# A change to a kernel

A Trainium2 kernel in Tile. Each change is traced through the code before it is run; then its result is given, and at the end why.

## The reference

~~~python
import jax, jax.numpy as jnp
from jax import lax
import numpy as np
D_MODEL = 1024
BATCH = 1
SEQ = 512
DEPTH = 2
CHUNK = 64
N_EVEN = (DEPTH + 1) // 2
N_ODD = DEPTH // 2
EPS = 1e-6
POOL_WINDOWS = (2, 4, 8, 16)
POOL_GROUP = D_MODEL // 8
POOL_WIDTH = POOL_GROUP * len(POOL_WINDOWS)
SC_WIDTH = D_MODEL // 2
SC_GROUPS = 8
CONV_WIDTH = 3
AB_IN = POOL_WIDTH + 3 * SC_WIDTH
AB_OUT = POOL_WIDTH + SC_WIDTH
GLA_HEADS = 4
GLA_DK = D_MODEL // 2
GLA_DV = D_MODEL
GLA_HK = GLA_DK // GLA_HEADS
GLA_HV = GLA_DV // GLA_HEADS
GLA_RANK = 16
GLA_TAU = 16.0
GLA_IN = 2 * GLA_DK + 2 * GLA_DV + GLA_RANK
D_FF = 2816
kernel_name = "hybrid_pool_shortconv_gla_convffn"
def rmsnorm(x, g):
    xf = x.astype(jnp.float32)
    y = xf * lax.rsqrt(jnp.mean(xf * xf, axis=-1, keepdims=True) + EPS)
    return (y * g.astype(jnp.float32)).astype(x.dtype)
def causal_dwconv(u, w, b):
    k = w.shape[0]
    s = u.shape[1]
    up = jnp.pad(u, ((0, 0), (k - 1, 0), (0, 0)))
    y = b
    for i in range(k):
        y = y + up[:, i:i + s] * w[i]
    return y
def pool_mixer(u, w, b, scale):
    bsz, s, _ = u.shape
    t = jnp.arange(1, s + 1, dtype=jnp.float32)[None, :, None]
    uf = u.astype(jnp.float32)
    outs = []
    for gi, win in enumerate(POOL_WINDOWS):
        ug = uf[..., gi * POOL_GROUP:(gi + 1) * POOL_GROUP]
        c = jnp.cumsum(ug, axis=1)
        c_lag = jnp.pad(c, ((0, 0), (win, 0), (0, 0)))[:, :s]
        mean = (c - c_lag) / jnp.minimum(t, float(win))
        outs.append(mean - ug)
    p = jnp.stack(outs, axis=2).astype(u.dtype)
    y = jnp.einsum('bsgc,gcd->bsgd', p, w).reshape(bsz, s, POOL_WIDTH) + b
    return y * scale
def gla_mixer(h, w_g2, b_g, norm_g):
    bsz, s, _ = h.shape
    f32 = jnp.float32
    q, k, v, r, gl = jnp.split(h, [GLA_DK, 2 * GLA_DK, 2 * GLA_DK + GLA_DV, 2 * GLA_DK + 2 * GLA_DV], axis=-1)
    g = jax.nn.log_sigmoid((gl @ w_g2 + b_g).astype(f32)) / GLA_TAU
    n = s // CHUNK
    def heads(t, hd):
        return t.astype(f32).reshape(bsz, n, CHUNK, GLA_HEADS, hd).transpose(0, 3, 1, 2, 4)
    q = heads(q, GLA_HK) * (GLA_HK ** -0.5)
    k = heads(k, GLA_HK)
    v = heads(v, GLA_HV)
    bcum = jnp.cumsum(heads(g, GLA_HK), axis=3)
    b_last = bcum[:, :, :, -1:]
    q_in = q * jnp.exp(bcum)
    k_in = k * jnp.exp(-bcum)
    mask = jnp.tril(jnp.ones((CHUNK, CHUNK), dtype=bool))
    att = jnp.where(mask, jnp.einsum('bhnlk,bhnmk->bhnlm', q_in, k_in), 0.0)
    o_intra = jnp.einsum('bhnlm,bhnmv->bhnlv', att, v)
    kv = jnp.einsum('bhnlk,bhnlv->bhnkv', k * jnp.exp(b_last - bcum), v)
    decay = jnp.exp(b_last[:, :, :, 0])
    def step(state, inp):
        kv_n, d_n = inp
        return d_n[..., None] * state + kv_n, state
    init = jnp.zeros((bsz, GLA_HEADS, GLA_HK, GLA_HV), f32)
    _, states = lax.scan(step, init, (jnp.moveaxis(kv, 2, 0), jnp.moveaxis(decay, 2, 0)))
    states = jnp.moveaxis(states, 0, 2)
    o = o_intra + jnp.einsum('bhnlk,bhnkv->bhnlv', q_in, states)
    o = o.transpose(0, 2, 3, 1, 4).reshape(bsz, s, GLA_HEADS, GLA_HV)
    o = o * lax.rsqrt(jnp.mean(o * o, axis=-1, keepdims=True) + EPS) * norm_g.astype(f32)
    o = o.reshape(bsz, s, GLA_DV) * jax.nn.silu(r.astype(f32))
    return o.astype(h.dtype)
def conv_ffn(h, w_up, conv_w, conv_b, w_down):
    u, v = jnp.split(h @ w_up, 2, axis=-1)
    u = causal_dwconv(u, conv_w, conv_b)
    return (jax.nn.gelu(u, approximate=False) * v) @ w_down
def setup_inputs(seed: int = 0) -> dict:
    key = jax.random.key(seed)
    ks = jax.random.split(key, 24)
    nrm = jax.random.normal
    f = jnp.float32
    return {
        "x": nrm(ks[0], (BATCH, SEQ, D_MODEL), f),
        "mix_norm": 1.0 + 0.02 * nrm(ks[1], (DEPTH, D_MODEL), f),
        "ffn_norm": 1.0 + 0.02 * nrm(ks[2], (DEPTH, D_MODEL), f),
        "ab_w_in": nrm(ks[3], (N_EVEN, D_MODEL, AB_IN), f) * D_MODEL ** -0.5,
        "pool_w": nrm(ks[4], (N_EVEN, len(POOL_WINDOWS), POOL_GROUP, POOL_GROUP), f) * POOL_GROUP ** -0.5,
        "pool_b": 0.02 * nrm(ks[5], (N_EVEN, POOL_WIDTH), f),
        "pool_scale": 1.0 + 0.02 * nrm(ks[6], (N_EVEN, POOL_WIDTH), f),
        "sc_conv_w": nrm(ks[7], (N_EVEN, CONV_WIDTH, SC_WIDTH), f) * CONV_WIDTH ** -0.5,
        "sc_conv_b": 0.02 * nrm(ks[8], (N_EVEN, SC_WIDTH), f),
        "ab_w_out": nrm(ks[9], (N_EVEN, AB_OUT, D_MODEL), f) * AB_OUT ** -0.5,
        "gla_w_in": nrm(ks[10], (N_ODD, D_MODEL, GLA_IN), f) * D_MODEL ** -0.5,
        "gla_w_g2": nrm(ks[11], (N_ODD, GLA_RANK, GLA_DK), f) * GLA_RANK ** -0.5,
        "gla_b_g": 0.1 * nrm(ks[12], (N_ODD, GLA_DK), f),
        "gla_norm": 1.0 + 0.02 * nrm(ks[13], (N_ODD, GLA_HV), f),
        "gla_w_out": nrm(ks[14], (N_ODD, GLA_DV, D_MODEL), f) * GLA_DV ** -0.5,
        "ffn_w_up": nrm(ks[15], (DEPTH, D_MODEL, 2 * D_FF), f) * D_MODEL ** -0.5,
        "ffn_conv_w": nrm(ks[16], (DEPTH, CONV_WIDTH, D_FF), f) * CONV_WIDTH ** -0.5,
        "ffn_conv_b": 0.02 * nrm(ks[17], (DEPTH, D_FF), f),
        "ffn_w_down": nrm(ks[18], (DEPTH, D_FF, D_MODEL), f) * D_FF ** -0.5,
        "final_norm": 1.0 + 0.02 * nrm(ks[19], (D_MODEL,), f),
    }
def reference(x, mix_norm, ffn_norm, ab_w_in, pool_w, pool_b, pool_scale, sc_conv_w, sc_conv_b,
              ab_w_out, gla_w_in, gla_w_g2, gla_b_g, gla_norm, gla_w_out, ffn_w_up, ffn_conv_w,
              ffn_conv_b, ffn_w_down, final_norm):
    for l in range(DEPTH):
        hn = rmsnorm(x, mix_norm[l])
        i = l // 2
        if l % 2 == 0:
            h = hn @ ab_w_in[i]
            pu, sb, sc, sx = jnp.split(h, [POOL_WIDTH, POOL_WIDTH + SC_WIDTH, POOL_WIDTH + 2 * SC_WIDTH], axis=-1)
            ya = pool_mixer(pu, pool_w[i], pool_b[i], pool_scale[i])
            yb = sb * causal_dwconv(sc * sx, sc_conv_w[i], sc_conv_b[i])
            y = jnp.concatenate([ya, yb], axis=-1) @ ab_w_out[i]
        else:
            y = gla_mixer(hn @ gla_w_in[i], gla_w_g2[i], gla_b_g[i], gla_norm[i]) @ gla_w_out[i]
        x = x + y
        x = x + conv_ffn(rmsnorm(x, ffn_norm[l]), ffn_w_up[l], ffn_conv_w[l], ffn_conv_b[l], ffn_w_down[l])
    return rmsnorm(x, final_norm)
_drawn_inputs = setup_inputs
def setup_inputs(seed=0):
    import zlib
    import numpy as np
    out = dict(_drawn_inputs(seed))
    spreads = {}
    factors = {'ffn_norm': 2.883,
     'pool_b': 3.753,
     'pool_scale': 4.369,
     'sc_conv_b': 4.108,
     'gla_b_g': 3.266,
     'gla_norm': 6.956,
     'ffn_conv_b': 4.32,
     'final_norm': 2.848}
    for name, (base, spread) in spreads.items():
        noise = np.random.default_rng([zlib.crc32(name.encode()), seed]).standard_normal(out[name].shape)
        drawn = base * np.exp(spread * noise) if base else spread * noise
        out[name] = __import__('jax').numpy.asarray(drawn.astype(out[name].dtype))
    for name, factor in factors.items():
        out[name] = (out[name] * factor).astype(out[name].dtype)
    return out
~~~

## The kernel

This version passes the check below. Parts that the changes do not touch are left out, as marked.

~~~python
from contextlib import ExitStack
import concourse.bass as bass
import concourse.tile as tile
from concourse import mybir
from concourse._compat import with_exitstack
F32 = mybir.dt.float32
F32R = mybir.dt.float32r
I32 = mybir.dt.int32
RSQRT_BITS = float(0x5F3759DF)
AF = mybir.ActivationFunctionType
ALU = mybir.AluOpType
P = 128
T = 512
D = 1024
KD = D // P
DFF = 2816
NF = DFF // P
WINDOWS = (2, 4, 8, 16)
CHUNK = 64
NCH = T // CHUNK
NTT = T // P
HEADS = 4
EPS = 1e-6
VG = 1040
RANK = 16
STACK = 96
VG_COLS = (272, 256, 256, 256)
VG_K = ((3, 3, 2), (4, 4), (4, 4), (4, 4))
WBLK = 1024
# ... lines 30 to 36 stand in the diff
HK = KD // 2
QUARTER = HK * P
TILE_ORDER = (0, 4, 1, 5, 2, 6, 3, 7)
UNIT = 1.364
MM = 0.2272
PAIR = 7 * UNIT
PLAIN = 8 * UNIT
NORM = 0.46
PE_AT = {"p1": 0, "p2": 1, "p6": 3, "p5": 5, "p7": 6, "p4": 9, "p3": 11}
LEFT = {
    "p1": ("a1", 0), "p2": ("a1", 1), "p6": ("s2", 0), "p5": ("s31p", 1), "p7": ("s31p", 0), "p4": ("a2", 1),
    "p3": ("a2", 0),
}
# ... lines 50 to 63 stand in the diff
for _name, _w in (
    ("mix0", 8), ("mix1", 8), ("ffn0", 8), ("ffn1", 8), ("fin", 8),
    ("pool_b", 4), ("pool_scale", 4), ("sc_w", 12), ("sc_b", 4),
    ("b_g", 4), ("gnorm", 2),
    ("fw0", 66), ("fw1", 66), ("fb0", 22), ("fb1", 22),
):
    COLS[_name] = _n
    _n += _w
NCOLS = _n
@with_exitstack
def trunk_kernel(ctx, tc, xT, cols, w_first, w_lead, w_ab, w_pool, w_abo, w_vg, w_qk, w_r, w_g2, w_go, w_up, w_dn, w_ds, w_de, out):
    nc = tc.nc
    V, S, G, PE = nc.vector, nc.scalar, nc.gpsimd, nc.tensor
    cp = ctx.enter_context(tc.tile_pool(name="cp", bufs=1))
    big = ctx.enter_context(tc.tile_pool(name="big", bufs=NBIG))
    wp = ctx.enter_context(tc.tile_pool(name="wp", bufs=3))
    wsp = ctx.enter_context(tc.tile_pool(name="wsp", bufs=4))
    hp = ctx.enter_context(tc.tile_pool(name="hp", bufs=2))
    sp = ctx.enter_context(tc.tile_pool(name="sp", bufs=2))
    ps = ctx.enter_context(tc.tile_pool(name="ps", bufs=8, space=bass.MemoryType.PSUM))
# ... lines 84 to 86 left out
    def open_stage(name, bufs=NSIDE):
# ... lines 88 to 90 left out
        stage[name] = stage["stack"].enter_context(tc.tile_pool(name=name, bufs=bufs))
    def side(dt=F32, name="s"):
        return stage["side"].tile([P, T], dt, tag="s", name=name)
    open_stage("side")
    def half(name):
        return hp.tile([P, H], F32, tag="h", name=name)
    def bank(name="ps"):
        return ps.tile([P, T], F32, tag="ps", name=name)
# ... lines 99 to 109 left out
    def lead_load(k0, k1):
        raw = wp.tile([P, WBLK], F32, tag="raw", name="raw_lead")[:, : (k1 - k0) * T]
        src = w_lead[k0 - 1 : k1 - 1].rearrange("k p n -> p k n")
        nc.sync.dma_start(raw.rearrange("p (k n) -> p k n", n=T), src)
        lead.append((raw, k0, k1))
    def x_load(k):
        nc.sync.dma_start(x[k], xT[k * P : (k + 1) * P, :])
    first = wp.tile([P, WBLK], F32, tag="raw", name="raw_lead")[:, : T + KD]
# ... lines 118 to 151 left out
    G.memset(ident, 1.0)
    G.affine_select(ident, ident, [[-1, P]], ALU.is_equal, 0.0, base=0, channel_multiplier=1)
    inv = cp.tile([P, 16], F32, tag="inv", name="inv")
    for t in range(16):
        G.memset(inv[:, t : t + 1], 1.0 / (t + 1))
    def f32(ap):
        return ap.bitcast(F32)
    def split(hi, lo, src):
        S.activation(hi, src, AF.Copy)
        V.tensor_tensor(lo, src, f32(hi), ALU.subtract)
    def down_blocks():
        yield from ((j, k0, kt) for k0, kt in zip(DOWN_AT, DOWN_K) for j in range(4))
        yield from ((j, k0, kt) for j in range(4, KD) for k0, kt in zip(DOWN_AT, DOWN_K))
    def weight_order():
# ... lines 166 to 170 left out
        for l in range(2):
            for j, k0, kt in down_blocks():
                yield w_dn[l, j, :, k0 * P : (k0 + kt) * P], kt, P, SKEW * (l == 1 and j == KD - 1)
            if l == 0:
                off = 0
                for n, ks in zip(VG_COLS, VG_K):
                    for kt in ks:
# ... lines 178 to 186 left out
    def fetch_steps():
        src, kt, n, *skew = next(order)
# ... lines 189 to 191 left out
        raw = wp.tile([P, WBLK], F32, tag="raw", name="raw")[:, :m]
        loads.append(nc.sync.dma_start(raw, src).ins)
        parts = []
        def high():
            parts.append(wsp.tile([P, WPITCH], F32R, tag="hi", name="hi")[:, h0 : h0 + m])
            S.activation(parts[0], raw, AF.Copy)
        def low():
            parts.append(wsp.tile([P, WPITCH], F32R, tag="lo", name="lo")[:, h0 : h0 + m])
            V.tensor_tensor(parts[1], raw, f32(parts[0]), ALU.subtract)
            ready.append([t.rearrange("p (k n) -> p k n", k=kt) for t in parts])
        return high, low
    def fetch():
        high, low = fetch_steps()
# ... lines 205 to 251 left out
    def square_acc(k, acc, ts=slice(0, T)):
# ... lines 253 to 262 left out
        S.activation(y, ssum, AF.Abs_reciprocal_sqrt, bias=eps_t, scale=1.0 / width)
# ... lines 264 to 294 left out
    def sums(acc, c0=0, n=NTT):
# ... lines 296 to 299 left out
    def norm_rows(acc, first, second):
# ... lines 301 to 303 left out
        after(second, lambda: S.activation(rs, spread_small(y4, NTT), AF.Copy))
        return y4, rs
    def conv_steps(u, wname, bname, j, nj):
        acc = []
        def tap(i):
# ... lines 309 to 311 left out
            else:
                a = acc[0][:, i:]
                V.scalar_tensor_tensor(a, u[:, : T - i], col(wname, (2 - i) * nj + j), a, ALU.mult, ALU.add)
# ... lines 315 to 323 left out
    lo_t, hi_t = slice(0, H), slice(H, T)
    k1, k2 = range(HK), range(HK, KD)
    def mix_parts(i, gname, minus_gain):
        m = {}
        def scale():
            m["x"] = slot(name="xg")
            S.activation(m["x"], x[i], AF.Copy, scale=col(gname, i))
        def first_sum():
# ... lines 332 to 335 left out
            V.tensor_tensor(m["t"][0][:, lo_t], xg[:, lo_t], xg[:, hi_t], ALU.subtract)
        def sums():
            xg, x2 = m["x"], x[i + HK]
            first_sum()
            ta, tb = m["t"]
            gain, minus = col(gname, i + HK), minus_gain[:, i : i + 1]
            V.scalar_tensor_tensor(tb[:, lo_t], x2[:, hi_t], gain, ta[:, lo_t], ALU.mult, ALU.add)
            V.scalar_tensor_tensor(tb[:, hi_t], x2[:, lo_t], minus, tb[:, lo_t], ALU.mult, ALU.add)
            V.scalar_tensor_tensor(ta[:, hi_t], x2[:, hi_t], gain, xg[:, hi_t], ALU.mult, ALU.subtract)
        def high():
            m["h"] = {}
            for n in (1, 0):
                m["h"][n] = slot(F32R, "th")
                S.activation(m["h"][n], m["t"][n], AF.Copy)
        def low():
            parts = {}
            for n in (1, 0):
                lo = slot(F32R, "tl")
                V.tensor_tensor(lo, m["t"][n], f32(m["h"][n]), ALU.subtract)
                parts[n] = m["h"][n], lo
            return parts
        return scale, first_sum, sums, high, low
    def operands(mixed):
        def of_x(ks, ts):
            return [xh[k][:, ts] for k in ks], [xl[k][:, ts] for k in ks]
        def of_mix(n, ts):
            return [mixed[i][n][0][:, ts] for i in k1], [mixed[i][n][1][:, ts] for i in k1]
        return {
            "p1": lambda: of_x(k1, lo_t), "p2": lambda: of_x(k2, lo_t), "p3": lambda: of_x(k2, hi_t),
            "p5": lambda: of_mix(0, lo_t), "p7": lambda: of_mix(0, hi_t),
            "p6": lambda: of_mix(1, lo_t), "p4": lambda: of_mix(1, hi_t),
        }
    events = []
    def at(t, fn):
        events.append((t, len(events), fn))
    planned = (mybir.EngineType.PE, mybir.EngineType.DVE, mybir.EngineType.Activation)
    tail = {}
    def run_plan():
        steps = sorted(events, key=lambda e: e[:2])
        events.clear()
        with tc.manual_schedule(engines=set(planned)):
            for n, (_, _, fn) in enumerate(steps):
# ... lines 378 to 390 left out
    def seven_weights(src, base, pool, sums, behind=False, lead=None, later=0.0, begin=(26.0, 20.0, 15.4, 9.7), early=0.0):
        w = {}
        def load_sum():
            s31 = w["s31"] = stage[pool].tile([P, WBLK], F32, tag="sum", name="s31", bufs=sums)
            part = src[:, None, D : D + QUARTER].broadcast_to([P, 2, QUARTER])
            nc.sync.dma_start(s31.rearrange("p (a n) -> p a n", a=2), part)
        def add_sum():
            part = src.rearrange("p (a n) -> p a n", a=4)[:, 0:4:3, :]
            G.dma_start(w["s31"].rearrange("p (a n) -> p a n", a=2), part, accum_op=ALU.add)
        def load_left():
            w["raw", 0] = wp.tile([P, WBLK], F32, tag="raw", name="raw")
            nc.sync.dma_start(w["raw", 0], src[:, :D])
        def load_right():
            w["raw", 1] = wp.tile([P, WBLK], F32, tag="raw", name="raw")
            nc.sync.dma_start(w["raw", 1][:, QUARTER:], src[:, D + QUARTER :])
        def tiles(kind, wide):
            if wide:
                return wsp.tile([P, WPITCH], F32R, tag=kind, name=kind)[:, SKEW : SKEW + WBLK]
            tag, bufs = "s" + kind[0], 2 if pool == "up" else 1
            return stage[pool].tile([P, T + 64], F32R, tag=tag, name=tag, bufs=bufs)[:, SKEW : SKEW + T]
        def high(name, src, wide=True):
            h = tiles("hi", wide)
            S.activation(h, src(), AF.Copy)
            w[name] = (h, src)
        def low(name, wide=True):
            h, src = w[name]
            lo = tiles("lo", wide)
            V.tensor_tensor(lo, src(), f32(h), ALU.subtract)
            w[name] = (h, lo)
        def s2_sum():
            s2 = w["raw", 1][:, :QUARTER]
            V.scalar_tensor_tensor(
                s2, w["s31"][:, QUARTER:], -1.0, w["raw", 0][:, :QUARTER], ALU.mult, ALU.subtract
            )
        def s4_sum():
            s2 = w["raw", 1][:, :QUARTER]
            V.tensor_tensor(s2, w["raw", 0][:, QUARTER:], s2, ALU.subtract)
# ... lines 428 to 430 left out
        at(base - begin[0], queued_sum if behind else load_sum)
        at(base - begin[1], add_sum)
        steps = (
            (lambda: high("a1", lambda: w["raw", 0])), (lambda: low("a1")), (lambda: high("s31p", lambda: w["s31"])),
            s2_sum, (lambda: high("s2", lambda: w["raw", 1][:, :QUARTER], False)), (lambda: low("s2", False)),
            s4_sum, (lambda: high("a2", lambda: w["raw", 1])), (lambda: low("s31p")), (lambda: low("a2")),
        )
        when = (-6.75, -4.35, -2.7, -2.4, -1.65, -0.95, -0.3, 1.55, 1.5, 3.3)
# ... lines 439 to 445 stand in the diff
            when = ((-9.5, -7.6, 2.6, -8.3, -7.0, -6.0, -5.3, -4.5, 4.3, -2.6), (-3.9, -1.9, -1.2, -2.4, -1.65, -0.95, -0.3, 2.4, 1.5, 4.6))[lead]
        at(base - (18.0 if lead == 0 else begin[2]), load_left)
        at(base - (13.0 if lead == 0 else begin[3]), load_right)
        for n, (t, step) in enumerate(zip(when, steps)):
            at(base + t + ((0, 0, 1.2, 1.2, 0.6, 0.6)[lead or 0] if 3 <= n <= 6 else later if n == 0 else 0.0) - (early if n < 7 else 0.0), step)
# ... lines 451 to 477 stand in the diff
            b[out] = bank("st" + out)
        piece, side = LEFT[name]
# ... lines 480 to 487 stand in the diff
            for k in range(len(a)):
                PE.matmul(
                    b[out][:, ts], wt[k], a[k],
                    start=first and i == 0 and k == 0, stop=i == 2 and k == len(a) - 1,
                    skip_group_check=True,
                )
    def negated(gname, t):
        minus = sp.tile([P, HK], F32, tag="mg", name="minus_gain", bufs=1)
        at(t, lambda: V.tensor_scalar(minus, colt[:, COLS[gname] + HK : COLS[gname] + KD], -1.0, None, ALU.mult))
        return minus
    def mix_out(name, gname, acc, lead, fetched):
        mixed = [None] * HK
        tile = 3 * KD * MM
# ... lines 501 to 503 left out
        def part(n, ks, first, last):
            if first:
                o[n] = (bank(name), *ready.pop(0))
            out, h, lo = o[n]
            accumulate(out, h[:, ks, :], lo[:, ks, :], y_h[ks], y_l[ks], first, last, loose=True)
        for ks, first in ((slice(0, 6), True), (slice(6, KD), False)):
            for n in range(lead):
                at(t, lambda n=n, ks=ks, first=first: part(n, ks, first, not first))
                t += 3 * (ks.stop - ks.start) * MM
                ends[n] = t
        for n in range(lead, KD):
            at(t, lambda n=n: part(n, slice(0, KD), True, True))
# ... lines 516 to 520 left out
        parts = [mix_parts(i, gname, minus) for i in range(HK)]
        sq = {}
        def outputs(n, j, e):
            def low():
                V.scalar_tensor_tensor(xl[j], x[j], col(gname, j), f32(xh[j]), ALU.mult, ALU.subtract)
            def square():
                sq[n] = acc if n == 0 else slot(name="sq")
                S.activation(sq[n], x[j], AF.Square)
                if 0 < n < KD - 1 and n != 2:
                    G.dma_start(acc if n % 2 else sq[2], sq[n], accum_op=ALU.add)
            def add_square():
                V.tensor_tensor(acc, acc, sq[2], ALU.add)
                V.tensor_tensor(acc, acc, sq[n], ALU.add)
            at(e + 0.1, lambda: V.tensor_tensor(x[j], o[n][0], x[j], ALU.add))
            at(e + 0.9, lambda: S.activation(xh[j], x[j], AF.Copy, scale=col(gname, j)))
            if j < HK:
                at(e + 1.6, parts[j][0])
                at(e + 2.3, square)
                at(e + 1.8, low)
                at(e + 3.0, parts[j][1])
            else:
                _, _, sums, high, split_low = parts[j - HK]
                def done():
                    mixed[j - HK] = split_low()
                at(e + 1.0, sums)
                at(e + 1.9, low)
                at(e + 2.0, high)
# ... lines 548 to 551 left out
        for n, j in enumerate(TILE_ORDER):
            outputs(n, j, ends[n])
        return mixed
    def ffn(l, acc, mixed, finish, ahead, halves_last=False):
        rs, norm = norm_wide(acc, D)
        rhs = {}
        ms = [None] * NF
        def conv_at(j, base, q):
            def tap(i):
                if i == 0:
                    q["tap"] = conv_steps(q["u"], f"fw{l}", f"fb{l}", j, NF)
# ... lines 563 to 570 left out
        def seven(j, base):
# ... lines 572 to 577 left out
            def keep(dst):
                S.activation(dst, b["x"][:, :H], AF.Copy)
            def keep_p1():
                q["k"] = slot(name="kk")
                keep(q["k"][:, lo_t])
# ... lines 583 to 585 left out
            def u_high():
                q["u"] = slot(name="u")
                V.scalar_tensor_tensor(q["u"][:, hi_t], b["yz"][:, hi_t], -1.0, q["k3"], ALU.mult, ALU.subtract)
            def u_scaled():
                V.tensor_tensor(q["u"], q["u"], rs, ALU.mult)
            for name, out, first, ts in (
                ("p1", "x", True, lo_t), ("p2", "yz", True, lo_t), ("p6", "x", False, lo_t), ("p5", "yz", False, hi_t),
                ("p7", "x", False, lo_t), ("p4", "x", False, lo_t), ("p3", "yz", False, hi_t),
            ):
                apart = j in (0, NF - 1)
                if apart and name == "p3":
                    out, first = "w", True
                when = PE_AT_FIRST if j == 0 else PE_AT_LAST if j == NF - 1 else PE_AT
                t = base + when[name] * UNIT + (NORM if j == 0 and when[name] > 4 else 0.0)
                for i in range(3) if j == 0 and name in ("p2", "p3") else (None,):
                    wait = 1.5 * UNIT if (name, i) == ("p2", 2) else (i or 0) * UNIT / 3
                    at(t + wait, lambda a=(name, out, first, ts, i, j == 0 and name in ("p2", "p3")): product(*a))
            late = UNIT + NORM if j == 0 else 0.0
            at(base + 1.45, keep_p1)
            at(base + (5.1 if j == 0 else 5.5 if j < 6 else 6.05), lambda: keep(q["k"][:, hi_t]))
# ... lines 606 to 608 left out
            at(after + 4.1, lambda: S.activation(q["u"][:, lo_t], b["x"][:, :H], AF.Copy, scale=-1.0))
            at(after + 4.5, u_scaled)
            conv_at(j, after, q)
            at(after + 10.4, lambda: V.tensor_tensor(q["k"], b["yz"], q["k"], ALU.add))
            if apart:
                hi_k = lambda: q["k"][:, hi_t]
                at(after + 10.5, lambda: V.tensor_tensor(hi_k(), b["w"][:, hi_t], hi_k(), ALU.add))
# ... lines 616 to 624 left out
        def mix_m(i, t):
            def low_part():
                if i % 2 == 0:
                    mixed_m["b1", i // 2] = slot(F32R, "bh"), slot(F32R, "bl")
                h, lo = [b[:, i % 2 * H : i % 2 * H + H] for b in mixed_m["b1", i // 2]]
                mixed_m["p1", i] = h, lo
                split(h, lo, ms[DOWN_LEFT[i]][:, lo_t])
            def right_part():
                h, lo = slot(F32R, "bh"), slot(F32R, "bl")
                split(h, lo, ms[DOWN_RIGHT[i]])
                mixed_m["p2", i] = h[:, lo_t], lo[:, lo_t]
                mixed_m["p3", i] = h[:, hi_t], lo[:, hi_t]
            def sums():
                m1, m2 = ms[DOWN_LEFT[i]], ms[DOWN_RIGHT[i]]
                V.tensor_tensor(m1[:, lo_t], m1[:, lo_t], m1[:, hi_t], ALU.subtract)
                V.tensor_tensor(m1[:, hi_t], m2[:, hi_t], m1[:, hi_t], ALU.subtract)
                V.tensor_tensor(m2[:, hi_t], m1[:, lo_t], m2[:, hi_t], ALU.add)
                V.tensor_tensor(m2[:, lo_t], m2[:, hi_t], m2[:, lo_t], ALU.subtract)
            def ta_part():
                h, lo = (xh[i], xl[i]) if i < HK else (slot(F32R, "eh"), slot(F32R, "el"))
                split(h, lo, ms[DOWN_LEFT[i]])
                mixed_m["p5", i] = h[:, lo_t], lo[:, lo_t]
                mixed_m["p7", i] = h[:, hi_t], lo[:, hi_t]
            def tb_part():
                h, lo = (xh[HK + i], xl[HK + i]) if i < HK else (slot(F32R, "eh"), slot(F32R, "el"))
                split(h, lo, ms[DOWN_RIGHT[i]])
                mixed_m["p6", i] = h[:, hi_t], lo[:, hi_t]
                mixed_m["p4", i] = h[:, lo_t], lo[:, lo_t]
            at(t, low_part)
            at(t + 0.4, right_part)
            at(t + 1.1, sums)
            at(t + 3.4, ta_part)
            at(t + 4.0, tb_part)
        for t, part in zip((5.9, 6.3, 7.99 * UNIT, 11.5, 12.0, 12.7, 13.4, 14.1), norm):
            at(t, part)
        def gelu_table():
            ready_in = sp.tile([P, 1], F32, tag="warm", name="warm", bufs=1)
            S.activation(ready_in, f32(ones_r)[:, 0:1], AF.Gelu)
        at(16.9, gelu_table)
        seven(0, 0.0)
        base = 5 * UNIT
        for j in range(1, NF):
            seven(j, base)
            base += PAIR + NORM * (j == 1)
        base -= PAIR
        at(base + 5.6, lambda: open_stage("dn", NDOWN))
        for t in (5.8, 6.6, 8.0, 10.3, 10.9, 11.5, 14.5, 15.2, 16.4, 17.6, 18.3, 19.0):
            at(base + t, split_m)
        for i in range(HD):
            mix_m(i, base + 20.5 + 6.2 * i)
        o, late, ops = {}, {}, {}
        def down(j, k0, kt):
            h, lo = ready.pop(0)
            first = j not in o
            if j not in o:
                o[j] = bank("dn")
            accumulate(o[j], h, lo, mh[k0 : k0 + kt], ml[k0 : k0 + kt], first, k0 + kt == NPLAIN, loose=True)
        def down_half(half, k0, kt):
            if half == 0:
                late[k0] = ready.pop(0)
            h, lo = late[k0]
            ts = slice(half * H, half * H + H)
            if k0 == 0:
                o["half"] = bank("dn")
            accumulate(
                o["half"][:, :H], h, lo,
                [m[:, ts] for m in mh[k0 : k0 + kt]], [m[:, ts] for m in ml[k0 : k0 + kt]],
                k0 == 0, k0 + kt == NPLAIN, each=tick,
            )
        def down_seven(p, base):
# ... lines 695 to 717 stand in the diff
            at(base + 3 * DOWN_UNIT + 0.1, lambda: keep("kk", hi_t))
            at(base + 4 * DOWN_UNIT + 0.2, lambda: add_p5("kk"))
            at(base + 5 * DOWN_UNIT + 0.1, lambda: keep("uu", hi_t))
            at(base + 5 * DOWN_UNIT + 0.6, lambda: add_p5("uu"))
            at(base + 7 * DOWN_UNIT + 0.1, lambda: keep("uu", lo_t))
            return q
        def add_x(j, out, ts=slice(0, T)):
            V.tensor_tensor(out, out, rs[:, ts], ALU.mult)
            V.tensor_tensor(x[j][:, ts], out, x[j][:, ts], ALU.add)
        def add_left(p):
            kk = parts[p]["kk"]
            V.tensor_tensor(kk, o[2 * p], kk, ALU.add)
            add_x(2 * p, kk)
        def add_right(p):
            uu = parts[p]["uu"]
            V.tensor_tensor(uu, o[2 * p + 1], uu, ALU.subtract)
            add_x(2 * p + 1, uu)
        def early_right(p):
# ... lines 736 to 738 left out
            V.tensor_tensor(x[j], x[j], q["uu"], ALU.subtract)
        t = base + 9 * UNIT
        blocks = list(down_blocks())
        parts = {}
        def plain_down(j, n=None):
            nonlocal t
            while blocks and n != 0 and (blocks[0][0] == j or (j == 0 and blocks[0][0] < 4)):
                jj, k0, kt = blocks.pop(0)
                n = n and n - 1
                first = t < base + 9.5 * UNIT
                block(t - 16.0, t - (9.3 if first else 6.0), t - (7.0 if first else 4.5))
                if halves_last and jj == KD - 1:
                    at(t, lambda a=(0, k0, kt): down_half(*a))
                    t += 1.5 * kt * MM
                else:
                    at(t, lambda a=(jj, k0, kt): down(*a))
                    t += 3 * kt * MM
        def sevens(p):
            nonlocal t
            parts[p] = down_seven(p, t)
            t += 7 * DOWN_UNIT
        def done_left(p, late=0.0):
            at(t + late + 0.3, lambda: add_left(p))
            at(t + late + 2.3, lambda: finish(2 * p))
        def done_right(p, t):
# ... lines 764 to 776 stand in the diff
                for i in range(KD - 2):
                    at(t + 0.5 + 1.3 * i, lambda i=i: pre_split(i, "mix1"))
            plain_down(j, n)
        if halves_last:
            at(t, lambda: add_x(KD - 1, o["half"][:, :H], lo_t))
            at(t, lambda: finish(KD - 1, 0))
            for k0, kt in zip(DOWN_AT, DOWN_K):
                at(t, lambda a=(1, k0, kt): down_half(*a))
                t += 1.5 * kt * MM
            at(t, lambda: add_x(KD - 1, o["half"][:, :H], hi_t))
            at(t, lambda: finish(KD - 1, 1))
        else:
            done_right(HK - 1, t + 0.3)
# ... lines 790 to 793 left out
    pus = [bank("pu") for g in range(4)]
    parts = {}
    def lead_split(n):
        raw, k0, k1 = lead[n]
        hi = wsp.tile([P, WPITCH], F32R, tag="hi", name="hi_lead")[:, : (k1 - k0) * T]
        lo = wsp.tile([P, WPITCH], F32R, tag="lo", name="lo_lead")[:, : (k1 - k0) * T]
        if n < 2:
            for c in (slice(0, 2 * P), slice(2 * P, T)):
                V.tensor_copy(hi[:, c], raw[:, c])
            for c in (slice(0, 2 * P), slice(2 * P, T)):
                V.tensor_tensor(lo[:, c], raw[:, c], f32(hi[:, c]), ALU.subtract)
        else:
            split(hi, lo, raw)
        for k in range(k0, k1):
            parts[k] = [t[:, (k - k0) * T : (k - k0 + 1) * T] for t in (hi, lo)]
    def lead_x(k):
        S.activation(xh[k], x[k], AF.Copy, scale=gains[:, k : k + 1])
        V.scalar_tensor_tensor(xl[k], x[k], gains[:, k : k + 1], f32(xh[k]), ALU.mult, ALU.subtract)
    def lead_products(k):
        for i, (w, a) in enumerate(((0, xh), (1, xh), (0, xl))):
# ... lines 814 to 818 left out
    with tc.manual_schedule(engines=set(planned)):
# ... lines 820 to 838 left out
        rs, norm = norm_wide(acc, D)
# ... lines 840 to 842 left out
        first_pc = bank("pc")
# ... lines 844 to 851 left out
    def pool_front(g, win, pu):
# ... lines 853 to 855 left out
        while sh < win:
            nxt = slot(name="pt")
            S.activation(nxt[:, :sh], cur[:, :sh], AF.Copy)
            V.tensor_tensor(nxt[:, sh:], cur[:, sh:], cur[:, : T - sh], ALU.add)
            cur, sh = nxt, sh * 2
        p = side(name="pp")
        V.scalar_tensor_tensor(p, cur, 1.0 / win, u, ALU.mult, ALU.subtract)
        V.tensor_tensor(p[:, :win], cur[:, :win], inv[:, :win], ALU.mult)
        V.tensor_tensor(p[:, :win], p[:, :win], u[:, :win], ALU.subtract)
        ph = side(F32R, "ph")
        pl = side(F32R, "pl")
        split(ph, pl, p)
        after(3 + 2 * g, lambda: pool_back(g, ph, pl))
    def pool_back(g, ph, pl):
        o = bank("po")
# ... lines 871 to 874 left out
        V.tensor_scalar(ya, o, col("pool_b", g), col("pool_scale", g), ALU.add, ALU.mult)
        split(y_h[g], y_l[g], ya)
    pw_raw = wp.tile([P, WBLK], F32, tag="raw", name="raw_pw")[:, : 4 * P]
    pw_h, pw_l = side(F32R, "pwh"), side(F32R, "pwl")
# ... lines 879 to 882 left out
    for g, win in enumerate(WINDOWS):
# ... lines 884 to 908 left out
    G.memset(starts, 1.0)
# ... lines 910 to 914 left out
    G.affine_select(mask3, mask3, [[0, NTT], [1, P]], ALU.is_ge, 0.0, base=0, channel_multiplier=-1)
# ... lines 916 to 957 left out
        S.activation(e, e, AF.Exp, scale=-1.0)
    def log_gate2(h):
        e = heads[h]["e"]
        S.activation(e, e, AF.Ln, bias=1.0)
# ... lines 962 to 981 left out
        S.activation(bc, bc, AF.Exp, scale=1.0 / 16.0)
        S.activation(ek, ek, AF.Exp, scale=1.0 / 16.0)
# ... lines 984 to 989 left out
        h, lo = ready.pop(0)
# ... lines 991 to 1008 left out
    wide = [P, NTT, CHUNK]
# ... lines 1010 to 1113 left out
    def out_gate(h, e, t, split):
# ... lines 1115 to 1117 left out
        def high():
            y_h[i] = slot(F32R, "yh")
            S.activation(y_h[i], sil[i], AF.Copy)
        def low():
            y_l[i] = slot(F32R, "yl")
            V.tensor_tensor(y_l[i], sil[i], f32(y_h[i]), ALU.subtract)
# ... lines 1124 to 1126 left out
    def mix_in_plan(i, t):
        scale, _, sums, high, low = mix_parts(i, "mix1", minus_gain)
# ... lines 1129 to 1148 left out
    for b, (n, ks) in enumerate(zip(VG_COLS, VG_K)):
# ... lines 1150 to 1176 left out
    def pair(src, kind, h, between=None, early=0.0, begin=(26.0, 20.0, 15.4, 9.7), calm=None):
# ... lines 1178 to 1182 left out
        def product(name):
            if not pair_ops:
                pair_ops.update(operands(mixed))
            out, first, ts = {
# ... lines 1187 to 1198 left out
            V.tensor_tensor(q[left], b["yz"], q[left], ALU.add)
# ... lines 1200 to 1297 left out
    def last(j, half=None):
# ... lines 1299 to 1301 left out
        if half is None:
            square_acc(j, acc)
            S.activation(x[j], x[j], AF.Copy, scale=col("fin", j))
# ... lines 1305 to 1308 left out
        ts = slice(half * 256, half * 256 + 256)
        sq = slot(name="sq")[:, :256]
        S.activation(sq, x[j][:, ts], AF.Square)
        y2 = sp.tile([P, 2], F32, tag="y2", name="y2")
        b = []
        def part(i, t):
            if not b:
                b.append(bank("ss"))
# ... lines 1317 to 1321 left out
        def root():
            y = sp.tile([P, 2], F32, tag="v2", name="y")
            t = sp.tile([P, 2], F32, tag="t2", name="t")
            S.activation(y, b[0][:, :2], AF.Abs_reciprocal_sqrt, bias=eps_t, scale=1.0 / D)
            V.scalar_tensor_tensor(t, b[0][:, :2], D * EPS, y, ALU.add, ALU.mult)
            V.scalar_tensor_tensor(t, t, -0.5 / D, y, ALU.mult, ALU.mult)
            V.scalar_tensor_tensor(y2, t, 1.5, y, ALU.add, ALU.mult)
        if half == 0:
            S.activation(x[j][:, ts], x[j][:, ts], AF.Copy, scale=col("fin", j))
            def both():
                part(0, acc[:, ts])
# ... lines 1333 to 1341 left out
        V.tensor_scalar(xf, x[j][:, ts], col("fin", j), None, ALU.mult)
        scale_first((4, 6))
        to = [[bank("to") for e in range(2)] for c in range(2)]
        def turn(k):
            for c in range(2):
                at = ts.start + c * P
                src = xf[:, c * P : (c + 1) * P] if k == j else x[k][:, at : at + P]
                PE.transpose(to[c][k // 4][:, k % 4 * P : k % 4 * P + P], src, ident)
        for k in range(5):
            turn(k)
        part(0, acc[:, ts])
# ... lines 1353 to 1356 left out
        for c in range(2):
            res = [slot(name="res") for e in range(2)]
            S.activation(res[0], to[c][0], AF.Copy, scale=y2[:, c : c + 1])
# ... lines 1360 to 1363 left out
    def scale_first(ks):
        ts, b = slice(0, 256), tokens[0]
        for k in ks:
            o3 = x3[:, k : k + 2, ts]
            V.tensor_tensor(o3, o3, b[:, None, :256].broadcast_to([P, 2, 256]), ALU.mult)
            nc.sync.dma_start(first_out[k * P : (k + 2) * P, :].rearrange("(a p) t -> p a t", p=P), o3)
    ffn(1, acc, mixed, last, 0, True)
_OUTS = [((2, D, T // 2), "float32")]
def _blocks(w, n):
    k = w.shape[0] // P
    b = w.shape[1] // n
    return w.reshape(k, P, b, n).transpose(2, 1, 0, 3).reshape(b, P, k * n)
def kernel(**inputs):
    import numpy as np
    import concourse.bacc as _bacc
    from concourse.bass_utils import run_bass_kernel_spmd as _run
    a = {k: np.asarray(v) for k, v in inputs.items()}
    def chunks(v):
        return v.reshape(-1, P).T
# ... lines 1383 to 1390 left out
    vg = np.concatenate([gw[:, 1024:1280], gw[:, 3072:3088], gw[:, 1280:2048]], axis=1).reshape(KD, P, VG)
    parts, c0 = [], 0
    for n, ks in zip(VG_COLS, VG_K):
        k0 = 0
        for kt in ks:
            parts.append(vg[k0 : k0 + kt, :, c0 : c0 + n].transpose(1, 0, 2).reshape(P, kt * n))
# ... lines 1397 to 1402 left out
    for l in range(2):
        b = _blocks(a["ffn_w_up"][l], P)
        up.append(np.concatenate([b[NF:], b[:NF]], axis=2))
    host = {
# ... lines 1407 to 1409 left out
        "w_lead": a["ab_w_in"][0][P:, : 4 * P].reshape(KD - 1, P, 4 * P),
        "w_ab": _blocks(a["ab_w_in"][0][:, 4 * P :], P),
        "w_pool": a["pool_w"][0].transpose(1, 0, 2).reshape(P, 4 * P),
        "w_abo": _blocks(a["ab_w_out"][0], P),
        "w_vg": np.concatenate(parts, axis=1),
        "w_qk": np.concatenate([_blocks(gw[:, :512], P), _blocks(gw[:, 512:1024], P)], axis=2),
        "w_r": _blocks(gw[:, 2048:3072], P).reshape(HEADS, 2, P, D).transpose(0, 2, 1, 3).reshape(HEADS, P, 2 * D),
        "w_g2": g2,
        "w_go": _blocks(a["gla_w_out"][0], P),
        "w_up": np.stack(up),
        "w_dn": np.stack([_blocks(a["ffn_w_down"][l][: NPLAIN * P], P) for l in range(2)]),
        "w_ds": np.stack([
            _blocks(a["ffn_w_down"][l][NPLAIN * P : NPLAIN * P + D], P).reshape(HK, 2, P, D).transpose(0, 2, 1, 3).reshape(HK, P, 2 * D)
# ... lines 1423 to 1433 stand in the diff
        arrays[f"in_{name}"] = v
        args.append(nc.dram_tensor(f"in_{name}", v.shape, mybir.dt.from_np(v.dtype), kind="ExternalInput").ap())
    for i, (shape, dtype) in enumerate(_OUTS):
        dt = mybir.dt.from_np(np.dtype(dtype))
        args.append(nc.dram_tensor(f"out_{i}", shape, dt, kind="ExternalOutput").ap())
    with tile.TileContext(nc) as tc:
        trunk_kernel(tc, *args)
    r = _run(nc, [arrays], core_ids=[0])
    o = r.results[0]["out_0"]
    return np.concatenate([o[0].T, o[1].reshape(T // 2, D)])[None]
~~~

## The check

Each version is built for the chip and then run in the instruction-level simulator with its race detector on. The run must end, and the outputs must be finite and agree with the reference within bounds. A version can fail by a data race, a semaphore race, a deadlock, NaN or inf, wrong values, a read of memory that it has not written, or a refusal by the build. The simulator fills memory that was never written with NaN and refuses most reads of bytes that still belong to an earlier tile. Tile gives a tile its slot at its first write; tiles of one tag take their slots in the order in which the code first writes them, while other ready work may be reordered; a deadlock over slots is found when the kernel is built.

## Change 1, to the kernel above

~~~diff
--- before.py
+++ after.py
@@ -30,7 +30,7 @@
 WPITCH = WBLK + 64
 SKEW = 19
 VG_SKEW = 48
-NBIG = 45
+NBIG = 48
 NSIDE = 8
 AHEAD = 1
 H = T // 2
@@ -50,14 +50,15 @@
 DOWN_SEVEN = ("p1", "p2", "p6", "p5", "p7", "p3", "p4")
 PE_AT_FIRST = {"p1": 0, "p2": 1, "p3": 2, "p6": 3, "p5": 4, "p7": 7, "p4": 9}
 PE_AT_LAST = {"p1": 0, "p2": 1, "p6": 3, "p5": 5, "p7": 6, "p3": 7, "p4": 8}
-HD = HK + 1
+HD = HK + 2
 NPLAIN = NF - 2 * HD
-DOWN_K = (6, 6)
-DOWN_AT = (0, 6)
+DOWN_K = (5, 5)
+DOWN_AT = (0, 5)
+EXTRA = 2 * P
 DOWN_UNIT = UNIT * HD / HK
-EXTRA_AT = {"a1": 0, "s31p": 2, "s2": 4, "a2": 5}
-DOWN_LEFT = [NPLAIN + i for i in range(HK)] + [NF - 2]
-DOWN_RIGHT = [NPLAIN + HK + i for i in range(HK)] + [NF - 1]
+EXTRA_AT = {"a1": (0, 0), "s31p": (0, 2), "s2": (1, 0), "a2": (1, 1)}
+DOWN_LEFT = [NPLAIN + i for i in range(HK)] + [NF - 4, NF - 3]
+DOWN_RIGHT = [NPLAIN + HK + i for i in range(HK)] + [NF - 2, NF - 1]
 NDOWN = 6
 COLS = {}
 _n = 0
@@ -439,7 +440,7 @@
         if pool == "up":
             when = (*when[:7], *((2.2, 1.5, 4.4) if lead is not None else (0.4, 1.5, 3.3)))
         if pool == "dn":
-            when = (-4.0, -2.9, 0.1, -2.6, -2.0, -0.7, -0.1, 2.5, 1.4, 4.5)
+            when = (-4.0, -2.9, 1.0, -2.6, -2.0, -0.7, -0.1, 4.3, 2.8, 5.6)
         if pool == "gla":
             when = (-6.75, -4.35, -2.1, -1.6, -0.9, -0.2, 0.5, 4.4, 1.5, 5.3)
         if lead is not None and lead < 2:
@@ -451,27 +452,32 @@
         return w
     def extra_weights(src, base):
         e = {}
+        blocks = src.rearrange("p (a n) -> p a n", a=4)
         def load():
-            e["raw"] = wp.tile([P, WBLK], F32, tag="raw", name="raw_e")[:, : 7 * P]
-            nc.sync.dma_start(e["raw"][:, : 2 * P], src[:, : 2 * P])
-            e["r"] = e["raw"].rearrange("p (a n) -> p a n", n=P)
-            nc.sync.dma_start(e["r"][:, 2:4, :], src[:, None, 2 * P : 3 * P].broadcast_to([P, 2, P]))
-            nc.sync.dma_start(e["r"][:, 6, :], src[:, 3 * P :])
+            raw = e["raw"] = wp.tile([P, WBLK], F32, tag="raw", name="raw_e")
+            nc.sync.dma_start(raw[:, : 2 * EXTRA], src[:, : 2 * EXTRA])
+            e["s31"] = raw[:, 2 * EXTRA :].rearrange("p (a n) -> p a n", a=2)
+            nc.sync.dma_start(e["s31"], blocks[:, 2:3, :].broadcast_to([P, 2, EXTRA]))
+        def add_sum():
+            G.dma_start(e["s31"], blocks[:, 0:4:3, :], accum_op=ALU.add)
         def sums():
-            r = e["r"]
-            V.tensor_tensor(r[:, 2:4, :], r[:, 2:4, :], r[:, 0:7:6, :], ALU.add)
-            V.scalar_tensor_tensor(r[:, 4, :], r[:, 3, :], -1.0, r[:, 0, :], ALU.mult, ALU.subtract)
-            V.tensor_tensor(r[:, 5, :], r[:, 1, :], r[:, 4, :], ALU.subtract)
-        def high():
-            e["hi"] = wsp.tile([P, WPITCH], F32R, tag="hi", name="hi_e")[:, SKEW : SKEW + 7 * P]
-            S.activation(e["hi"], e["raw"], AF.Copy)
-        def low():
-            e["lo"] = wsp.tile([P, WPITCH], F32R, tag="lo", name="lo_e")[:, SKEW : SKEW + 7 * P]
-            V.tensor_tensor(e["lo"], e["raw"], f32(e["hi"]), ALU.subtract)
-        at(base - 12.0, load)
-        at(base - 7.0, sums)
-        at(base - 3.0, high)
-        at(base - 1.7, low)
+            r = e["raw"]
+            V.scalar_tensor_tensor(r[:, :EXTRA], r[:, 3 * EXTRA :], -1.0, r[:, :EXTRA], ALU.mult, ALU.subtract)
+            V.tensor_tensor(r[:, EXTRA : 2 * EXTRA], r[:, EXTRA : 2 * EXTRA], r[:, :EXTRA], ALU.subtract)
+            nc.sync.dma_start(r[:, 2 * EXTRA : 3 * EXTRA], src[:, 3 * EXTRA :])
+        def high(i, wide):
+            e["hi", i] = wsp.tile([P, WPITCH], F32R, tag="hi", name="hi_e")[:, SKEW : SKEW + wide]
+            S.activation(e["hi", i], e["raw"][:, :wide], AF.Copy)
+        def low(i, wide):
+            e["lo", i] = wsp.tile([P, WPITCH], F32R, tag="lo", name="lo_e")[:, SKEW : SKEW + wide]
+            V.tensor_tensor(e["lo", i], e["raw"][:, :wide], f32(e["hi", i]), ALU.subtract)
+        at(base - 14.0, load)
+        at(base - 9.0, add_sum)
+        at(base - 3.0, lambda: high(0, WBLK))
+        at(base - 1.7, lambda: low(0, WBLK))
+        at(base - 1.5, sums)
+        at(base + 0.9, lambda: high(1, 3 * EXTRA))
+        at(base + 2.2, lambda: low(1, 3 * EXTRA))
         return e
     def seven_product(w, b, ops, name, out, first, ts, only=None, low_last=False, extra=None):
         if out not in b:
@@ -480,8 +486,9 @@
         ks = [slice(side * QUARTER + k * P, side * QUARTER + (k + 1) * P) for k in range(HK)]
         h, lo = [[t[:, c] for c in ks] for t in w[piece]]
         if extra:
-            c = (EXTRA_AT[piece] + side) * P
-            h, lo = h + [extra["hi"][:, c : c + P]], lo + [extra["lo"][:, c : c + P]]
+            i, c = EXTRA_AT[piece]
+            ks = [slice((c + side) * EXTRA + k * P, (c + side) * EXTRA + (k + 1) * P) for k in range(HD - HK)]
+            h, lo = [x0 + [extra[e, i][:, c] for c in ks] for x0, e in ((h, "hi"), (lo, "lo"))]
         ah, al = ops[name]()
         for i in range(3) if only is None else (only,):
             wt, a = ((h, ah), (lo, ah), (h, al))[i] if low_last else ((h, ah), (h, al), (lo, ah))[i]
@@ -695,23 +702,26 @@
             w = seven_weights(w_ds[l, p], base, "dn", 2)
             extra = extra_weights(w_de[l, p], base)
             b, q = {}, {}
+            x_t, z_t = (lo_t, hi_t) if p % 2 == 0 else (hi_t, lo_t)
             def product(name):
                 if not ops:
                     for n in LEFT:
                         ops[n] = lambda n=n: [[mixed_m[n, i][e] for i in range(HD)] for e in range(2)]
                 b["yz"] = o.get(2 * p)
+                if "xz" not in b:
+                    b["xz"] = o["xz"] = o.get("xz") or bank("stxz")
                 out, first, ts = {
-                    "p1": ("x", True, lo_t), "p2": ("yz", False, lo_t), "p6": ("x", False, lo_t),
-                    "p5": ("z", True, lo_t), "p7": ("x", False, lo_t), "p3": ("yz", False, hi_t),
-                    "p4": ("x", False, lo_t),
+                    "p1": ("xz", True, x_t), "p2": ("yz", False, lo_t), "p6": ("xz", False, x_t),
+                    "p5": ("xz", True, z_t), "p7": ("xz", False, x_t), "p3": ("yz", False, hi_t),
+                    "p4": ("xz", False, x_t),
                 }[name]
                 seven_product(w, b, ops, name, out, first, ts, extra=extra)
             def keep(tile, ts):
                 if tile not in q:
                     q[tile] = slot(name=tile)
-                S.activation(q[tile][:, ts], b["x"][:, lo_t], AF.Copy)
+                S.activation(q[tile][:, ts], b["xz"][:, x_t], AF.Copy)
             def add_p5(tile):
-                V.tensor_tensor(q[tile][:, hi_t], b["z"][:, lo_t], q[tile][:, hi_t], ALU.add)
+                V.tensor_tensor(q[tile][:, hi_t], b["xz"][:, z_t], q[tile][:, hi_t], ALU.add)
             for n, name in enumerate(DOWN_SEVEN):
                 at(base + n * DOWN_UNIT, lambda name=name: product(name))
             at(base + 1 * DOWN_UNIT + 0.1, lambda: keep("kk", lo_t))
@@ -764,13 +774,13 @@
             at(t, lambda: add_right(p))
             at(t + 2.4, lambda: finish(2 * p + 1))
         plain_down(0)
-        plain_down(4)
-        plain_down(5, 1)
-        for p, (j, n) in enumerate(((5, 1), (6, 1), (6, 1), (7, 2))):
+        for j in range(4, KD - 1):
+            plain_down(j)
+        for p, (j, n) in enumerate(((7, 0), (7, 0), (7, 0), (7, 2))):
             sevens(p)
-            done_left(p, 4.2 if n == 1 else 0.0)
+            done_left(p)
             if p < HK - 1:
-                done_right(p, t + 1.5 * n * NPLAIN * MM + 3.2)
+                done_right(p, t + 3.2)
             elif halves_last:
                 at(t + 0.5, lambda: early_right(p))
             else:
@@ -1423,11 +1433,11 @@
             for l in range(2)
         ]),
         "w_de": np.stack([
-            _blocks(a["ffn_w_down"][l][NPLAIN * P + D :], P).reshape(HK, 2, P, 2 * P).transpose(0, 2, 1, 3).reshape(HK, P, 4 * P)
+            _blocks(a["ffn_w_down"][l][NPLAIN * P + D :], P).reshape(HK, 2, P, 4 * P).transpose(0, 2, 1, 3).reshape(HK, P, 8 * P)
             for l in range(2)
         ]),
     }
-    nc = _bacc.Bacc("TRN2", target_bir_lowering=False, num_devices=1, dynamic_dma_scratch_size=8192)
+    nc = _bacc.Bacc("TRN2", target_bir_lowering=False, num_devices=1, dynamic_dma_scratch_size=2048)
     arrays, args = {}, []
     for name, v in host.items():
         v = np.ascontiguousarray(v)
~~~

### Trace

1. The diff in order.
   - `NBIG` goes 45 to 48: three more 2048-byte slots.
   - `HD` goes 5 to 6, `NPLAIN` 12 to 10, `DOWN_K` (6,6) to (5,5), `DOWN_AT` (0,6) to (0,5). `EXTRA` is 256, `DOWN_UNIT` 2.046.
   - `EXTRA_AT` becomes (tile, block) pairs. `DOWN_LEFT` is 10..13, 18, 19 and `DOWN_RIGHT` is 14..17, 20, 21.
   - The "dn" `when` times move.
   - `extra_weights` uses a full 1024-wide "raw" tile, an accumulating DMA, a late sync DMA, and two "hi"/"lo" tiles each.
   - `seven_product` picks two extra k tiles.
   - `down_seven` replaces banks "x" and "z" by one bank `o["xz"]`, with halves `x_t` and `z_t` that swap with `p`.
   - All plain blocks of j = 4..6 go ahead of the sevens.
   - `w_de` gets 8*P columns, and the DMA scratch goes 8192 to 2048.

2. Space. The new slots add 3 * 512 * 4 = 6144 bytes and the scratch gives back 8192 - 2048 = 6144 bytes. The printed growth is zero, since `wp` and `wsp` tiles keep their maximum sizes. Whether 2048 bytes of scratch suffice for the accumulating DMAs is not decided by the printed lines.

3. Host shapes. The rows of `w_de` start at 10*128 + 1024 = 2304, leaving 512, which is four k tiles 18..21. `_blocks(..., P)` gives (8, 128, 512), and the reshape to (4, 2, P, 512) and the transpose give (4, P, 1024). The quarters of 256 are A11 (left output, k 18, 19), A12 (k 20, 21), A21 and A22. These match `DOWN_LEFT` and `DOWN_RIGHT` entries 4 and 5.

4. Are the extra sums right? `load` fills columns 0..511 with A11, A12 and columns 512..1023 with A21 twice. `add_sum` adds quarters 0 and 3, giving A21+A11 and A21+A22. `high(0)` and `low(0)` at -3.0 and -1.7 read this before `sums` at -1.5 overwrites it. Then r0 = -(A21+A22) - A11, r1 = A12 - r0, and the sync DMA puts A22 in r2. The old code's `r[:, 4]`, `r[:, 5]`, `r[:, 6]` hold the same three values. `(1, 0)` plus side 0 reads r0, and `(1, 1)` plus sides 0 and 1 reads r1 and r2. The indices hold for both k values, and columns end at 768, the width `3 * EXTRA`.

5. "raw" with 3 slots. For one base: left from -15.4 to -0.1, extra from -14 to +2.2, right from -9.7 to +5.6. The next base is +14.32, so its loads come at -1.08, +0.32 and +4.62. They wait for releases at -0.1, +2.2 and +5.6. Could the late A22 DMA sit behind a load that waits on it? It is written at -1.5, ahead of the +0.32 load that needs the extra tile's release. Its own input comes from `src`, and the columns it overwrites are read before it by `high(0)` and `low(0)`, so no cycle appears in that order.

6. "hi" with 4 slots. Per pair the order is a1 (-4.0), e0 (-3.0), e1 (0.9), s31p (1.0), a2 (4.3). a1 is last read by p2 at 2.05, so a2 finds a slot. The previous pair's e1 and a2 are read by p4 at -2.04, so e1 at 0.9 finds a slot; at -3.0 the live ones are two old tiles plus a1 and e0, four in all. After the last pair the first plain block's `high` is at 8.3, after p7 at 8.18. This does not block either.

7. Banks. Before the first seven, `o[0]` to `o[6]` are live, and "stxz" makes eight, the size of `ps`. `add_left(0)` frees `o[0]` before j = 7 asks for one. In `seven_product`, `if out not in b` is met by `b["xz"]`, which is set first.

8. `split_m` is still scheduled 12 times while `NPLAIN` is 10. Its body is left out, so nothing is concluded.

9. The shared bank. What do the start flags do? The call is `start=first and i == 0 and k == 0`. For p = 0, `x_t` is columns 0..255 and `z_t` is 256..511 of the same 2 KiB bank, over all 128 partitions.
   - p1, first True: the first matmul clears the written bits of the bank, overwrites columns 0..255 and sets their bits. The remaining 17 of 3*6 matmuls add.
   - Keep "kk" lo copies p1.
   - p6, first False: adds, so x = p1+p6. Keep "kk" hi copies it at unit 3.
   - p5 is `("xz", True, z_t)`. Its first matmul starts again, in columns 256..511.
   - p7, first False, is to add onto p1+p6 in columns 0..255.

10. Does p5's start reach columns 0..255? The Trainium skill's PSUM page says a `first_mm` matmul clears the bits over the whole 2 KiB bank in the quadrants it writes, whichever columns it writes, leaving the data. So the bits of columns 0..255 are clear after p5. p7's first matmul finds them clear and overwrites, and its later ones add to that. x is then p7, not p1+p6+p7. The old code had p5 in a bank "z" of its own, where its start harmed nothing.

11. Could a later line repair it? `keep("uu", hi_t)` at unit 5 copies p7 alone and `add_p5("uu")` adds p5. p4 adds onto p7, so `keep("uu", lo_t)` copies p7+p4 instead of p1+p6+p7+p4. `add_right` computes `o[2 * p + 1]` minus uu and nothing adds p1+p6 back. `early_right` is partly unseen but uses the same `q["uu"]`. For p = 1 the halves swap and the same start clears columns 256..511. All four right output tiles are hit, in both layers. The "kk" tiles are right, having been copied before p5.

12. Is the error finite and large? p1+p6 is a sum of full products over six k tiles, the size of the down projection itself. No unwritten bytes are read, because an overwrite needs no old data. `skip_group_check=True` turns off a group check. The swap between pairs does protect a late keep from the next p1: a start clears bits and not data, and the next p1 writes the other half.

13. Weighing. The slot orders, the sums and the host layout hold where printed. The smaller scratch and the unseen `split_m` are possible troubles only. The second start in bank "xz" is certain on every schedule, since the PE order p1, p6, p5, p7 is fixed. The forecast is that the kernel builds, runs to the end and gives finite outputs that are wrong in half of the model columns after each down projection.

Verdict before the run: it gives wrong values (chance of passing: 6 in 100).

### Result

The version gave wrong values.

~~~text
output 0 (1, 512, 1024): relative error 1.027e+00 (under 2e-2 is asked for); farthest at (0, 373, 507): -9.834418296813965 for 5.790560245513916
~~~

## Trying a fix

Steps 9 to 11 found this: p5's `True` clears the written bits of p1+p6 in bank "xz", so p7 overwrites them. The relative error 1.027e+00, farthest at (0, 373, 507), fits lost sums. p5 must start nothing; p1's start already clears its half.

~~~diff
--- before.py
+++ after.py
@@ -713,5 +713,5 @@
                 out, first, ts = {
                     "p1": ("xz", True, x_t), "p2": ("yz", False, lo_t), "p6": ("xz", False, x_t),
-                    "p5": ("xz", True, z_t), "p7": ("xz", False, x_t), "p3": ("yz", False, hi_t),
+                    "p5": ("xz", False, z_t), "p7": ("xz", False, x_t), "p3": ("yz", False, hi_t),
                     "p4": ("xz", False, x_t),
                 }[name]
~~~

Each pair's p1 clears the bits of the whole bank, so p5's first matmul overwrites columns `z_t` although it does not start, and its later ones add. The bits of `x_t` stay set for p7 and p4. The next p1 clears bits only, and p5 reuses the old x half after its keeps. No slot, byte or instruction is added. A second fault could hide in the left-out `split_m` or `early_right`, but the printed sums and layouts agree. Chance of passing: 91 in 100.

The patched version passed the check.

The pass confirms that p5 without a start gives right values in the shared bank; the patched version was not run on a chip. It cures the fault, adds no instruction or order, and gives up nothing of the change. Banks of their own for the two groups would be another place to mend, but at the price of the sharing and of the plain order: with `o[0]` to `o[6]` live they would make nine, and `ps` has eight. That the left-out `split_m` and `early_right` hide nothing was a guess, borne out only by this run.

## Why change 1 failed

The deciding rule is the one on the Trainium skill's PSUM page: a start clears the written bits of the whole bank in the quadrants written and leaves the data. A matmul without a start overwrites where the bit is clear, which is why p1's start also serves p5. A chip would be harmed too: the rule is measured on trn2, and it raises no error.

The trace in hindsight. Steps 9 to 11 decided it: p5's second start, the bank-wide clear, and the missing p1+p6 in "uu". One reason in step 11 is false: the "kk" tiles are not wholly copied before p5. p5 is placed at `base + 3 * DOWN_UNIT` and `keep("kk", hi_t)` at 0.1 after that, so only the lo half is copied earlier. The hi half is still right, because p5's start clears bits and leaves the data, and p7 comes a unit later. The half of the columns in step 13 describes what layer 0's down projection adds; layer 1 then works on the wrong x, so the error reaches the other columns too. The recounts hold: 6144 bytes each way, 14.32 per pair, seven banks plus one.

The patched version passed with the change's slot orders, bank count and plain order left as they were, so steps 5 to 7 stand in the simulator. It also keeps the scratch of 2048 bytes, so the doubt in step 2 is settled for this check. Step 8 rested on the left-out body of `split_m`; the twelve calls did not stop the version from passing, though no printed line shows what they do.

To carry over. When two accumulation groups are packed into column halves of one PSUM bank in the same quadrants, list the matmuls in issue order and check that no start flag falls between the first and last matmul of the other group, since disjoint columns do not protect it. A group that has no start of its own and relies on an earlier start needs that start in the same bank and quadrants, issued after the last matmul that wrote its columns, so that it finds their bits clear.
